# A change to a kernel

A Trainium2 kernel in Tile. Each change is traced through the code before it is run; then its result is given, and at the end why.

## The inputs

From the reference program:

~~~python
D_MODEL = 1024
BATCH = 1
SEQ = 256
DEPTH = 2
N_MIXERS = 3
N_HEADS = 8
HEAD_DIM = D_MODEL // N_HEADS
ROT_DIM = HEAD_DIM // 4
ROPE_THETA = 500000.0
MOBA_BLOCK = 256
MOBA_TOPK = 3
Q_CHUNK = 16
POOL_WINDOWS = (2, 4, 8, 16)
N_POOL_GROUPS = len(POOL_WINDOWS)
POOL_GROUP_DIM = D_MODEL // N_POOL_GROUPS
CONV_WIDTH = 3
D_FF = 4 * D_MODEL
NORM_EPS = 1e-6
NEG_INF = -1e30
CHUNK = 64
N_A_LAYERS = DEPTH // 2
N_B_LAYERS = DEPTH - N_A_LAYERS
MLA_HEADS = 8
Q_LORA = 384
KV_LORA = 256
NOPE_DIM = 128
ROPE_DIM = 64
V_DIM = 128
ROPE_THETA_2 = 10000.0
Q_BLOCK = 128
B_HEADS = 16
B_HEAD_DIM = 64
LEFT_CHUNKS = 8
BAND = (LEFT_CHUNKS + 1) * CHUNK
MAX_REL = 256
REL_TABLE = MAX_REL + CHUNK
D_FF_2 = -(-8 * D_MODEL // (3 * 256)) * 256
EPS = 1e-6
_drawn_inputs = setup_inputs
def setup_inputs(seed=0):
    out = dict(first_inputs(seed))
    for name, value in second_inputs(seed + 1).items():
        if name != "x":
            out[name + "_2"] = value
    return out
def setup_inputs(seed=0):
    import zlib
    import numpy as np
    out = dict(_drawn_inputs(seed))
    spreads = {}
    factors = {'norm_mix': 4.478, 'mla_g_q_2': 4.225, 'b_rel_table_2': 3.767}
    for name, (base, spread) in spreads.items():
        noise = np.random.default_rng([zlib.crc32(name.encode()), seed]).standard_normal(out[name].shape)
        drawn = base * np.exp(spread * noise) if base else spread * noise
        out[name] = __import__('jax').numpy.asarray(drawn.astype(out[name].dtype))
    for name, factor in factors.items():
        out[name] = (out[name] * factor).astype(out[name].dtype)
    return out
~~~

## The kernel

This version passes the check below. Parts that the changes do not touch are left out, as marked.

~~~python
import math
from collections import deque
from contextlib import ExitStack
import numpy as np
import concourse.bass as bass
import concourse.tile as tile
from concourse import mybir
F32 = mybir.dt.float32
R32 = mybir.dt.float32r
BF = mybir.dt.bfloat16
I32 = mybir.dt.int32
AF = mybir.ActivationFunctionType
OP = mybir.AluOpType
AX = mybir.AxisListType
P = 128
S = 256
D = 1024
KD = D // P
EPS = 1e-6
NEG = -1e30
FF1 = 4096
FF2 = 2816
KF2 = FF2 // P
SC1 = 1.0 / math.sqrt(128.0)
SC2 = 192.0 ** -0.5
SC3 = 64.0 ** -0.5
TWO_PI = 2.0 * math.pi
C1 = 6.28125
C2 = 0.0019350051879882812
C3 = TWO_PI - C1 - C2
MAGIC = 12582912.0
PI_SAFE = 3.1415925
ROWS = {"norm_mlp": (0, 16), "norm_final": (16, 8), "pool_scale": (24, 8), "attn_pre_g_2": (32, 16),
        "attn_post_g_2": (48, 16), "ffn_pre_g_2": (64, 16), "ffn_post_g_2": (80, 16),
        "kv_src_g_2": (96, 8), "mla_g_q_2": (104, 3), "mla_g_kv_2": (107, 2)}
NROWS = 109
WINDOWS = (2, 4, 8, 16)
NC_COLS = 3 * P + 4
POOL_T0 = P + 16
MLA_ORDER = (('ukv', 0), ('ukv', 1), ('ukv', 2), ('uq', 0), ('ukv', 3), ('uq', 1), ('uq', 2), ('uq', 3))
class Chunk:
    def __init__(self, key, k, c, parts, splits):
        self.key, self.k, self.c, self.parts = key, k, c, parts
        self.splits = [s if callable(s[0]) else (lambda t, s=s: t[:, s[0], s[1]],) * 2 for s in splits]
        self.raw = self.hi = self.lo = None
class Stream:
    def __init__(self, nc, pool, chunks, n_raw, n_split):
        self.nc, self.pool, self.chunks = nc, pool, chunks
        self.n_raw, self.n_split = n_raw, n_split
        self.di = self.sj = self.ss = self.used = self.freed = 0
        self.stop = None
    def dma(self):
        if self.di >= len(self.chunks):
            return
        c = self.chunks[self.di]
        c.raw = self.pool.tile([P, c.k, c.c], F32, name="raw", tag="raw", bufs=self.n_raw)
        for ks, cs, src in c.parts:
            self.nc.sync.dma_start(c.raw[:, ks, cs], src)
        self.di += 1
    def _split(self):
        c = self.chunks[self.sj]
        if self.ss == 0:
            c.hi = self.pool.tile([P, c.k, c.c], R32, name="hi", tag="hi", bufs=self.n_split)
            c.lo = self.pool.tile([P, c.k, c.c], R32, name="lo", tag="lo", bufs=self.n_split)
        dst, src = c.splits[self.ss]
        hi, lo, raw = dst(c.hi), dst(c.lo), src(c.raw)
        self.nc.scalar.activation(hi, raw, AF.Copy)
        self.nc.vector.tensor_sub(lo, raw, hi.bitcast(F32))
        self.ss += 1
# ... lines 70 to 74 left out
    def pump(self, n):
        while (n > 0 and self.sj < len(self.chunks) and self.sj < self.freed + self.n_split
               and (self.sj, self.ss) != self.stop):
            self._split()
            n -= 1
    def next(self, key, part=False):
        j = self.used
        c = self.chunks[j]
        assert c.key == key, (c.key, key)
        while self.sj <= j and not (part and (self.sj, self.ss) == self.stop):
            assert self.sj < self.freed + self.n_split, key
            self._split()
        self.used += 1
        return c
    def free(self, n=1):
        for c in self.chunks[self.freed:self.freed + n]:
            c.hi = c.lo = None
        self.freed += n
def build(tc, A, out, probe=None):
    nc = tc.nc
    with ExitStack() as ctx:
        cp = ctx.enter_context(tc.tile_pool(name="cp", bufs=1))
        wp = ctx.enter_context(tc.tile_pool(name="wp", bufs=1))
        rp = ctx.enter_context(tc.tile_pool(name="rp", bufs=1))
        sp = ctx.enter_context(tc.tile_pool(name="sp", bufs=1))
        pp = ctx.enter_context(tc.tile_pool(name="pp", bufs=1, space=bass.MemoryType.PSUM))
        _body(nc, tc, A, out, cp, wp, rp, sp, pp, probe)
def _chunks(A):
    full = slice(None)
    cs = []
    def add(key, w, k0, k, c0, c, splits=None):
        src = w[k0 * P:(k0 + k) * P, c0:c0 + c].rearrange("(k p) c -> p k c", p=P)
        if splits is None:
            h = (k + 1) // 2
            splits = [(slice(0, h), full), (slice(h, k), full)]
        cs.append(Chunk(key, k, c, [(full, full, src)], splits))
    wqkv = A["attn_w_qkv"][0]
    wr = wqkv.rearrange("(k p) c -> p k c", p=P)
    q4 = [(slice(2 * i, 2 * i + 2), full) for i in range(4)]
    cs.append(Chunk(("wv", 0), 8, 256, [(k, c, wr[:, k, 2048:2304]) for k, c in q4], q4))
    for c in range(1, 4):
        add(("wv", c), wqkv, 0, 8, 2048 + 256 * c, 256)
    for hp in range(4):
        add(("wq", hp), wqkv, 0, 8, 256 * hp, 256)
        add(("wk", hp), wqkv, 0, 8, 1024 + 256 * hp, 256)
    def rows2(key, w, nk):
        for c in range(nk // 2):
            add((key, c), w, 2 * c, 2, 0, 1024)
    rows2("wo", A["attn_w_o"][0], KD)
    def mlp(i):
        for c in range(16):
            add(("up", i, c), A["mlp_w_up"][i], 0, 8, 256 * c, 256)
        for mp in range(4):
            for q in range(4):
                add(("down", i, mp, q), A["mlp_w_down"][i], 8 * q, 8, 256 * mp, 256)
    mlp(0)
    pool = A["pool_w"][0].rearrange("g (k p) c -> p (g k) c", p=P)
    cs.append(Chunk("pool", 8, 256, [(full, full, pool)], [(slice(2 * g, 2 * g + 2), full) for g in range(4)]))
    mlp(1)
    wa = A["mla_w_a_2"][0]
# ... lines 135 to 137 left out
    cs.append(Chunk(("wa", 2), 8, 256,
                    [(full, slice(0, 128), war[:, :, 256:384]), (full, slice(128, 192), war[:, :, 640:704]),
                     (full, slice(192, 256), war[:, :, 640:704])],
                    [(slice(0, 4), full), (slice(4, 8), full)]))
    for key, hp in MLA_ORDER:
        if key == "ukv":
            add(("ukv", hp), A["mla_w_ukv_2"][0], 0, 2, 512 * hp, 512, [(full, full)])
            continue
        add(("uq", hp), A["mla_w_uq_2"][0], 0, 3, 384 * hp, 384,
            [(lambda t: t[:, :, 0:256].rearrange("p k (h c) -> p k h c", h=2),
              lambda t: t.rearrange("p k (h c) -> p k h c", h=2)[:, :, :, 0:128]),
             (lambda t: t[:, :, 256:384].rearrange("p k (h c) -> p k h c", h=2),
              lambda t: t.rearrange("p k (h c) -> p k h c", h=2)[:, :, :, 128:192])])
    rows2("mo", A["mla_w_o_2"][0], KD)
    def ffn_in(i):
        for c in range(11):
            add(("gate", i, c), A["ffn_w_gate_2"][i], 0, 8, 256 * c, 256)
            add(("fup", i, c), A["ffn_w_up_2"][i], 0, 8, 256 * c, 256)
    ffn_in(0)
    rows2("fdown", A["ffn_w_down_2"][0], KF2)
    wkv = A["w_kv_shared_2"]
    for c in range(4):
        add(("bv", c), wkv, 0, 8, 1024 + 256 * c, 256)
    for j in range(4):
        add(("bq", j), A["b_w_q_2"][0], 0, 8, 256 * j, 256)
        add(("bk", j), wkv, 0, 8, 256 * j, 256)
    rows2("bo", A["b_w_o_2"][0], KD)
    ffn_in(1)
    rows2("ldown", A["ffn_w_down_2"][1], KF2)
    return cs
def _body(nc, tc, A, out, cp, wp, rp, sp, pp, probe):
    mm = nc.tensor.matmul
    act = nc.scalar.activation
    tt = nc.vector.tensor_tensor
    stt = nc.vector.scalar_tensor_tensor
    def R(shape, dt=F32, name="r"):
        return rp.tile(shape, dt, name=name, tag="R", bufs=10)
    def scr(name, shape, dt=F32, bufs=2):
        return sp.tile(shape, dt, name=name, tag=name, bufs=bufs)
    def w1():
        return scr("w1", [P, S], bufs=6)
    def w2():
        return scr("w2", [P, 2, S], bufs=4)
    def acc():
        return pp.tile([P, 2, S], F32, name="acc", tag="acc", bufs=4)
    def ptile():
        return pp.tile([P, 512], F32, name="pt", tag="pt", bufs=2)
    def stile():
        return pp.tile([P, 512], F32, name="s", tag="s", bufs=2)
    def ch(t):
        return slice(t * P, (t + 1) * P)
    nc.scalar.preload_act_table(AF.Sin)
    ident = cp.tile([P, P], F32, name="ident")
    nc.scalar.dma_start(ident, A["consts"][:, 0:P])
    nmr = cp.tile([16, P], F32, name="nmr")
    nc.scalar.dma_start(nmr, A["norm_mix"].rearrange("l (k c) -> (l k) c", c=P))
    x_tok = R([P, 2, D], name="x_tok")
    for hf, q in ((0, nc.sync), (1, nc.scalar)):
        for t in range(2):
            hs = slice(512 * hf, 512 * hf + 512)
            q.dma_start(x_tok[:, t, hs], A["x"][0, ch(t), hs])
    st = Stream(nc, wp, _chunks(A), 4, 3)
    for _ in range(4):
        st.dma()
    cst = cp.tile([P, 2 * P + 4], F32, name="cst")
    nc.gpsimd.dma_start(cst, A["consts"][:, P:NC_COLS])
    tab = R([P, 6, S], name="tab1")
    cos2 = cp.tile([P, S], F32, name="cos2")
    sin2 = cp.tile([P, S], F32, name="sin2")
    rope_t = ((tab[:32, 0], tab[:32, 1]), (cos2, sin2))
    def load_pos(i):
        a, dst = A[("positions", "positions_2")[i]], rope_t[i][1]
        nc.gpsimd.dma_start(dst.bitcast(I32), bass.AP(tensor=a.tensor, offset=a.offset,
                                                      ap=[[0, dst.shape[0]], [1, S]]))
    load_pos(0)
    rows = cp.tile([P, P], F32, name="rows")
# ... lines 214 to 217 left out
    ones = cp.tile([P, 1], F32, name="ones")
    nc.vector.memset(ones, 1.0)
    nhalf = cp.tile([P, 4], F32, name="nhalf")
    nc.vector.memset(nhalf, -0.5)
    mone = cp.tile([P, 2], F32, name="mone")
    nc.vector.memset(mone, -1.0)
    xT = cp.tile([P, KD, S], F32, name="xT")
    hold = [False]
    evq = deque()
    threads = []
    def flush():
        while evq and not hold[0]:
            evq.popleft()()
    def advance(point):
        for th in list(threads):
            if th[1] != point:
                continue
            if th[2] > 1:
                th[2] -= 1
                continue
            try:
                w = next(th[0])
                th[1], th[2] = w if isinstance(w, tuple) else (w, 1)
            except StopIteration:
                threads.remove(th)
    def both():
        advance("pre")
        flush()
        advance("post")
        flush()
    def step(f, evac=None, pump=2):
        f()
        advance("pre")
        if pump:
            st.pump(1)
        if evac is not None:
            evq.append(evac)
        flush()
        advance("post")
        flush()
        st.pump(pump - 1)
    def pump_after(*ins):
        with ExitStack() as q:
            for i in ins:
                q.enter_context(tc.issue_after(i.ins))
            st.pump(1)
    def spawn(g, point="post", n=1):
        threads.append([g, point, n])
    def drain():
        while threads:
            both()
    def mmA(ps, c, X, wk, xk, ms, first, last=False, cols=None):
        n = len(wk)
        for i in range(n):
            for p, (w, x) in enumerate(((c.hi, X[0]), (c.lo, X[0]), (c.hi, X[1]))):
                for j, m in enumerate(ms):
                    mm(ps[:, m], w[:, wk[i], cols[j] if cols else ch(m)], x[:, xk[i], :],
                       start=first and i == 0 and j == 0 and p == 0,
                       stop=last and i == n - 1 and p == 2, skip_group_check=True)
    def mmB(outs, c, X, wk, xk, first, last=False, cols=slice(None), ts=(0, 1), each=False):
        n = len(wk)
        for i in range(n):
            for p, (w, x) in enumerate(((c.hi, X[0]), (c.lo, X[0]), (c.hi, X[1]))):
                for j, t in enumerate(ts):
                    r = mm(outs[t], x[:, xk[i], ch(t)], w[:, wk[i], cols],
                           start=first and i == 0 and (each or j == 0) and p == 0,
                           stop=last and i == n - 1 and p == 2, skip_group_check=True)
        return r
    def split_to(hi, lo, src, g):
        a = act(hi, src, AF.Copy, scale=g)
        return a, stt(lo, src, g, hi.bitcast(F32), op0=OP.mult, op1=OP.subtract)
    def sum_cols(ps, col, Ssum):
        s1 = Ssum.total()
        for t in range(2):
            mm(ps[:, col + t:col + t + 1], s1[:, ch(t)], ones, start=True, stop=True, skip_group_check=True)
    def rsqrt(o, v):
        nc.gpsimd.tensor_tensor(o, v, nhalf[:, :v.shape[-1]], op=OP.pow)
    def small(n):
        return sp.tile([P, n], F32, name="small", tag="small", bufs=16)
    def r_cols(Ssum):
        ps = ptile()
        sum_cols(ps, 0, Ssum)
        v = small(2)
        nc.vector.tensor_scalar(v, ps[:, 0:2], 1.0 / D, EPS, op0=OP.mult, op1=OP.add)
        r = small(2)
        rsqrt(r, v)
        return r
    def bcast(cols, dst, eng="act"):
        n = cols.shape[-1]
        for b in range(0, n, 4):
            ps = ptile()
            m = min(4, n - b)
            for i in range(m):
                nc.tensor.transpose(ps[:, ch(i)], cols[:, b + i:b + i + 1].to_broadcast([P, P]), ident)
            o = dst[:, b // 2:(b + m) // 2].rearrange("p a s -> p (a s)")
            if eng == "act":
                act(o, ps[:, :m * P], AF.Copy)
            else:
                nc.vector.tensor_copy(o, ps[:, :m * P])
    def rb_tile():
        return sp.tile([P, 1, S], F32, name="rb", tag="rb", bufs=2)
    def rchain(Ssum, res):
        Ssum.total()
        yield "post"
        r = r_cols(Ssum)
        yield "post"
        rb = rb_tile()
        bcast(r, rb)
        res["r"], res["rb"] = r, rb
        hold[0] = False
    class Sum:
        def __init__(self):
            self.t = None
            self.have = [False, False]
        def add(self, src, a, b, scale=None, last=False):
            kw = {} if scale is None else {"scale": scale}
            if self.t is None:
                self.t = sp.tile([P, 2, S], F32, name="ssum", tag="ssum", bufs=3)
            if not any(self.have[a:b]):
                act(self.t[:, a:b], src, AF.Square, **kw)
            else:
                assert all(self.have[a:b])
                q = w2()
                act(q[:, a:b], src, AF.Square, **kw)
                e = nc.vector if last else nc.gpsimd
                e.tensor_tensor(self.t[:, a:b], self.t[:, a:b], q[:, a:b], op=OP.add)
            for i in range(a, b):
                self.have[i] = True
        def total(self):
            if self.have[1]:
                tt(self.t[:, 0], self.t[:, 0], self.t[:, 1], OP.add)
                self.have[1] = False
            return self.t[:, 0]
    def new_x():
        return (R([P, KD, S], R32, "xh"), R([P, KD, S], R32, "xl"))
    def res_evac(c, ps, X, g, Ssum, a, b, scale=None):
        xs = xT[:, 2 * c + a:2 * c + b, :]
        tt(xs, ps[:, a:b], xs, OP.add)
        for m in range(2 * c + a, 2 * c + b):
            split_to(X[0][:, m], X[1][:, m], xT[:, m], g[:, m:m + 1])
        Ssum.add(xs, a, b)
    ps = ptile()
    nc.tensor.transpose(ps[:, :16], nmr, ident[:16, :16])
    gm = cp.tile([P, 16], F32, name="gm")
    nc.vector.tensor_copy(gm, ps[:, :16])
    X = new_x()
    xb = []
    def x_turn(kp):
        b = (ptile() if kp < 2 else stile()).rearrange("p (a s) -> p a s", a=2)
        xb.append(b)
        for i in range(2):
            for t in range(2):
                nc.tensor.transpose(b[:, i, ch(t)], x_tok[:, t, ch(2 * kp + i)], ident)
    def x_split(kp):
        for k in (2 * kp, 2 * kp + 1):
            q = split_to(X[0][:, k], X[1][:, k], xb[kp][:, k % 2], gm[:, k:k + 1])
        return q
# ... lines 375 to 407 left out
    rc1 = cp.tile([P, 2], F32, name="rc1")
# ... lines 409 to 437 left out
    identb = cp.tile([P, P], BF, name="identb")
    trib = cp.tile([P, P], BF, name="trib")
    blkb = cp.tile([P, P], BF, name="blkb")
    cols = cp.tile([P, P], F32, name="cols")
    ga = cp.tile([P, KD], F32, name="ga")
# ... lines 443 to 465 left out
    def gcol(name, layer=0):
        r0 = ROWS[name][0] + KD * layer
        return cols[:, r0:r0 + KD]
    spawn(setup(), "pre", 2)
    def exps(src0, src1, m):
        p = scr("p", [P, 384], bufs=4)
        l = small(4)
        act(p[:, 0:128], src0, AF.Exp, bias=m[:, 0:1], accum_out=l[:, 0:1])
        act(p[:, 128:384], src1, AF.Exp, bias=m[:, 1:2], accum_out=l[:, 1:2])
        return p, l
    def normalize(p, l):
        nc.gpsimd.tensor_tensor(l[:, 2:4], l[:, 0:2], mone, op=OP.pow)
        nc.gpsimd.tensor_scalar(p[:, 0:128], p[:, 0:128], l[:, 2:3], None, op0=OP.mult)
        nc.gpsimd.tensor_scalar(p[:, 128:384], p[:, 128:384], l[:, 3:4], None, op0=OP.mult)
    def neg_max(s):
        m = small(2)
        nc.vector.tensor_reduce(m[:, 0:1], s[:, 0:128], AX.X, OP.max, negate=True)
        nc.vector.tensor_reduce(m[:, 1:2], s[:, 128:384], AX.X, OP.max, negate=True)
        return m
    def p_transposed(p):
        pt = ptile()
        for i in range(3):
            nc.tensor.transpose(pt[:, ch(i)], p[:, ch(i)], ident)
        pT = scr("pT", [P, 384], bufs=2)
        act(pT, pt[:, :384], AF.Copy)
        return pT
    def pv(o, pT, v, cs):
        mm(o, v[:, 0, cs], pT[:, 0:256], start=True, stop=False, skip_group_check=True)
        mm(o[:, 128:256], v[:, 1, cs], pT[:, 256:384], start=False, stop=True, skip_group_check=True)
    def scores(s, pairs, mask):
        for q0, n, k in ((0, 128, 0), (128, 256, 128)):
            for i, (q, kk) in enumerate(pairs):
                mm(s[:, k:k + n], q[:, q0:q0 + 128], kk[:, :n], start=(i == 0),
                   stop=(mask is None and i == len(pairs) - 1), skip_group_check=True)
            if mask is not None:
                mm(s[:, k + n - 128:k + n], identb, mask, start=False, stop=True, skip_group_check=True)
    def head(pairs, mask, v, cs, O, h, done, late=1, when=lambda: True):
        while not when():
            yield "post"
        s = stile()
        scores(s, pairs, mask)
        m = neg_max(s)
        yield "pre"
        p, l = exps(s[:, 0:128], s[:, 128:384], m)
        yield "pre"
        normalize(p, l)
        yield "post", late
        pT = p_transposed(p)
        yield "post"
        o = ptile()
        pv(o[:, :S], pT, v, cs)
        act(O[0][:, h], o[:, :S], AF.Copy)
        tt(O[1][:, h], o[:, :S], O[0][:, h].bitcast(F32), OP.subtract)
        done.add(h)
    def wait_for(ready, k):
        while k not in ready:
            assert threads
            both()
    def proj_features(key, O, ready, evac):
        bs = [acc() for _ in range(4)]
        for c in range(3):
            w = st.next((key, c))
            for kk in range(2):
                k = 2 * c + kk
                wait_for(ready, k)
                def f():
                    for i, b in enumerate(bs):
                        mmA(b, w, O, [kk], [k], [0, 1], k == 0, cols=[ch(2 * i), ch(2 * i + 1)])
                step(f)
            st.free()
        w = st.next((key, 3))
        for k in (6, 7):
            wait_for(ready, k)
        for i, b in enumerate(bs):
            step(lambda: mmA(b, w, O, [0, 1], [6, 7], [0, 1], False, True, cols=[ch(2 * i), ch(2 * i + 1)]),
                 lambda i=i, b=b: evac(i, b, 0, 2), pump=0 if i else 2)
        st.free()
        flush()
    def full(b):
        return b.rearrange("p a s -> p (a s)")
    def proj_tokens(key, get, nk, ready, after, tail=1):
        bs = [[full(acc()) for _ in range(2)] for _ in range(2)]
        def f(w, ks, outs, first, last):
            for i, k in enumerate(ks):
                X_, xk = get(k)
                for p_, (w_, x_) in enumerate(((w.hi, X_[0]), (w.lo, X_[0]), (w.hi, X_[1]))):
                    for t, n in outs:
                        mm(bs[t][n], x_[:, xk, ch(t)], w_[:, k % 2, 512 * n:512 * n + 512],
                           start=first and i == 0 and p_ == 0, stop=last and i == len(ks) - 1 and p_ == 2,
                           skip_group_check=True)
        nch = nk // 2
        al = [(t, n) for t in range(2) for n in range(2)]
        for c in range(nch - tail):
            w = st.next((key, c))
            for k in (2 * c, 2 * c + 1):
                if ready is not None:
                    wait_for(ready, k)
                step(lambda: f(w, [k], al, k == 0, False))
            st.free()
        if ready is not None:
            for k in range(2 * (nch - tail), nk):
                wait_for(ready, k)
        ws = [st.next((key, c)) for c in range(nch - tail, nch)]
        if tail == 1:
            st.stop = (st.used + 1, 1)
        for t, n in al:
            for c, w in zip(range(nch - tail, nch), ws):
                step(lambda: f(w, [2 * c, 2 * c + 1], [(t, n)], False, c == nch - 1),
                     (lambda t=t: after(t, n, bs[t])) if c == nch - 1 else None, pump=0 if t else 2)
        st.free(tail)
        flush()
# ... lines 577 to 579 left out
    O = (R([P, KD, S], R32, "oh"), R([P, KD, S], R32, "ol"))
    def v_evac(b, c, rc):
        for t in range(2):
            act(v[:, t, 256 * c:256 * c + 256], b[:, t], AF.Copy, scale=rc[:, t:t + 1])
    K4 = ([0, 1, 2, 3], [4, 5, 6, 7])
    step(lambda: mmB(outs0, w0, X, [6, 7], [6, 7], False, True), lambda: v_evac(b0, 0, rc1))
    st.free()
    for c in range(1, 4):
# ... lines 588 to 593 left out
    def rope_evac(b, dst, hp, which):
        a, bb = tabs[which]
        d = dst[:, 2 * hp:2 * hp + 2]
        tt(d, b, a[:, None, :].to_broadcast([P, 2, S]), OP.mult)
        sh = w2()[:32]
        nc.vector.stream_shuffle(sh, b[:32], mask=[(q + 16) % 32 for q in range(32)])
        tt(sh, sh, bb[:, None, :].to_broadcast([32, 2, S]), OP.mult)
        tt(d[:32], d[:32], sh, OP.add)
    ready = set()
    for hp in range(4):
        for key, dst, which in (("wq", qT, "q"), ("wk", kT, "k")):
            w = st.next((key, hp))
            b = acc()
            for hf in range(2):
                step(lambda: mmA(b, w, X, K4[hf], K4[hf], [0, 1], hf == 0, hf == 1),
                     (lambda b=b, dst=dst, which=which: rope_evac(b, dst, hp, which)) if hf else None)
            st.free()
        for i in range(2):
            h = 2 * hp + i
            spawn(head([(qT[:, h], kT[:, h])], trib, v, ch(h), O, h, ready, 1 + (hp==0)), "post", 2 + i)
    X = new_x()
    Ss = Sum()
    g = gcol("norm_mlp", 0)
    proj_features("wo", O, ready, lambda c, b, a, e: res_evac(c, b, X, g, Ss, a, e))
    del v, qT, kT, O
    def dump(name):
        if probe and name in probe:
            nc.sync.dma_start(probe[name], xT)
    dump("x_attn")
    def bc2(rb):
        return rb[:, 0:1, :].to_broadcast([P, 2, S])
    def mlp(i, X, Ss, outer, evac_down):
        H = [[R([P, KD, S], R32, n) for _ in range(4)] for n in ("hh", "hl")]
        res = {}
        hold[0] = True
        def up_evac(b, c):
            t = w2()
            stt(t, b, 0.0, bc2(res["rb"]), op0=OP.max, op1=OP.mult)
            q = w2()
            act(q, t, AF.Square)
            hi = H[0][c // 4][:, 2 * (c % 4):2 * (c % 4) + 2]
            lo = H[1][c // 4][:, 2 * (c % 4):2 * (c % 4) + 2]
            act(hi, q, AF.Copy)
            tt(lo, q, hi.bitcast(F32), OP.subtract)
        c0 = 0
        if outer is not None:
            ws = [st.next(("up", i, 0)), st.next(("up", i, 1), part=True)]
            bs = [acc(), acc()]
            for k in range(KD):
                q = outer(k)
                for c in range(2):
                    mmA(bs[c], ws[c], X, [k], [k], [0, 1], k == 0, k == KD - 1)
                if k == 1:
                    st.stop = None
                if k in (1, 4, 6):
                    pump_after(*q)
            st.free(2)
            for c in range(2):
                evq.append(lambda c=c: up_evac(bs[c], c))
            c0 = 2
        spawn(rchain(Ss, res), "pre", 2 + (i == 0))
        for c in range(c0, 16):
            w = st.next(("up", i, c))
            b = acc()
            for hf in range(2):
                step(lambda: mmA(b, w, X, K4[hf], K4[hf], [0, 1], hf == 0, hf == 1),
                     (lambda b=b, c=c: up_evac(b, c)) if hf else None)
            st.free()
        flush()
        for mp in range(4):
            bs = [acc(), acc()] if mp == 3 else [acc()] * 2
            b = bs[0]
            for q in range(4):
                w = st.next(("down", i, mp, q))
                Hq = (H[0][q], H[1][q])
                if mp == 3 and q == 3:
                    for m in range(2):
                        step(lambda: mmA(bs[m], w, Hq, list(range(8)), list(range(8)), [m], False, True),
                             lambda b=bs[m], m=m: evac_down(3, b, m, m + 1))
                else:
                    for hf in range(2):
                        step(lambda: [mmA(bs[m[0]], w, Hq, K4[hf], K4[hf], m, q == 0 and hf == 0, q == 3 and hf == 1)
                                      for m in (([0], [1]) if mp == 3 else ([0, 1],))],
                             (lambda b=b, mp=mp: evac_down(mp, b, 0, 2)) if hf and q == 3 else None)
                st.free()
        flush()
    class NextX:
        def __init__(self):
            self.x = None
        def get(self):
            if self.x is None:
                self.x = new_x()
            return self.x
    load_pos(1)
    spawn(rope(1, x_last), "pre", 12)
    nx = NextX()
    Sp = Sum()
    g_pool = gm[:, 8:16]
    mlp(0, X, Ss, None, lambda c, b, a, e: res_evac(c, b, nx.get(), g_pool, Sp, a, e))
    dump("x_mlp0")
    X = nx.get()
    pw = R([P, 4, POOL_T0 + P], name="pw")
    nc.gpsimd.dma_start(pw, A["poolmat"].rearrange("p (g c) -> p g c", g=4))
    zt = R([P, 2, D], name="zt")
    w = st.next("pool")
    st.stop = (st.used + 1, 1)
    zb = [acc() for _ in range(4)]
    for gi in range(4):
        mmB([zb[gi][:, 0], zb[gi][:, 1]], w, X, [2 * gi, 2 * gi + 1], [2 * gi, 2 * gi + 1], True, True)
        st.pump(1 if gi < 2 else 0)
        if gi == 2:
            rp_ = r_cols(Sp)
    st.free()
    for gi in range(4):
        for t in range(2):
            z = zt[:, t, 256 * gi:256 * gi + 256]
            if t and gi < 2:
                nc.vector.tensor_scalar(z, zb[gi][:, t], rp_[:, t:t + 1], None, op0=OP.mult)
            else:
                act(z, zb[gi][:, t], AF.Copy, scale=rp_[:, t:t + 1])
    ls = gcol("pool_scale")
    X = new_x()
# ... lines 716 to 718 left out
    def pool_tile(m):
        gi = m // 2
        b = ptile()
        mm(b[:, :POOL_T0], zt[:, 0, ch(m)], pw[:, gi, :POOL_T0], start=True, stop=False, skip_group_check=True)
        mm(b[:, P:S], zt[:, 1, ch(m)], pw[:, gi, POOL_T0:], start=False, stop=True, skip_group_check=True)
        stt(xT[:, m], b[:, :S], ls[:, m:m + 1], xT[:, m], op0=OP.mult, op1=OP.add)
        queue[0] = split_to(X[0][:, m], X[1][:, m], xT[:, m], g1[:, m:m + 1])
        Ss.add(xT[:, m:m + 1], m % 2, m % 2 + 1)
    def pool_outer(k):
        if k == 0:
            pool_tile(0)
            pool_tile(1)
            pool_tile(2)
        elif k + 2 < KD:
            pool_tile(k + 2)
        return queue[0]
    nx = NextX()
    S0, S1 = Sum(), None
    S1 = Sum()
    gf = gcol("norm_final")
    def last_evac(c, b, a, e):
        res_evac(c, b, nx.get(), ga, S0, a, e)
        for m in range(2 * c + a, 2 * c + e):
            S1.add(xT[:, m:m + 1], m % 2, m % 2 + 1, scale=gf[:, m:m + 1])
    mlp(1, X, Ss, pool_outer, last_evac)
    del zt, pw
    dump("x_b1")
    X = nx.get()
    ch_, cl_ = R([P, 5, S], R32, "ch"), R([P, 5, S], R32, "cl")
    CQ = (ch_, cl_)
    Sq, Skv = Sum(), Sum()
    krr = w1()
    krs = w1()
    gq, gkv = cols[:, 104:107], cols[:, 107:109]
    col8 = cp.tile([P, 8], F32, name="col8")
    tab2 = R([P, KD, S], name="tab2")
    rb8 = tab2[:, 0:4]
    def chain_a():
        S0.total()
        S1.total()
        yield "post"
        ps = ptile()
        sum_cols(ps, 0, S0)
        sum_cols(ps, 2, S1)
        v = small(2)
# ... lines 764 to 772 left out
        tt(col8[:, 2:4], col8[:, 2:4], col8[:, 0:2], OP.mult)
        yield "post"
    spawn(chain_a(), "pre", 2)
    def wa_evac(b, c):
        for i in range(2 if c < 2 else 1):
            m = (3 + i, i, 2)[c]
            g_ = gkv[:, i:i + 1] if c == 0 else gq[:, m:m + 1]
            split_to(ch_[:, m], cl_[:, m], b[:, i], g_)
        if c < 2:
            (Skv, Sq)[c].add(b, 0, 2)
        else:
            Sq.add(b[:, 0:1], 0, 1, last=True)
            nc.vector.tensor_copy(krr, b[:, 1])
            for q in range(4):
                act(krs[32 * q:32 * q + 32], b[32 * (q ^ 1):32 * (q ^ 1) + 32, 1], AF.Copy)
    def chain_r(Ssum, width, o, n):
        Ssum.total()
        yield "post"
        ps = ptile()
        sum_cols(ps, 0, Ssum)
# ... lines 793 to 798 left out
        tt(o, u[:, 2:4], col8[:, 2:4], OP.mult)
        yield "post", n
    def chain_kv():
        yield from chain_r(Skv, 256, col8[:, 4:6], 1)
        bcast(col8[:, 0:6], rb8[:, 0:3])
    def chain_q():
        yield from chain_r(Sq, 384, col8[:, 6:8], 2)
        nc.vector.tensor_scalar(col8[:, 6:8], col8[:, 6:8], SC2, None, op0=OP.mult)
        bcast(col8[:, 6:8], rb8[:, 3:4])
        tt(rq["cq"], cos2, rb8[:, 3], OP.mult)
        tt(rq["sq"], sin2, rb8[:, 3], OP.mult)
        rq["free"] = True
        hold[0] = False
        yield "pre"
        tt(krr, krr, cos2, OP.mult)
        tt(krs, krs, sin2, OP.mult)
        tt(krr, krr, krs, OP.add)
        last = tt(krr, krr, rb8[:, 1], OP.mult)
        rq["roped"] = True
        yield "pre"
        for k in range(KD):
            with tc.issue_after(last.ins):
                stt(xT[:, k], xT[:, k], gf[:, k:k + 1], rb8[:, 0], op0=OP.mult, op1=OP.mult)
            if k % 2:
                yield "pre"
    rq = {"kr": krr, "cq": tab2[:, 6], "sq": tab2[:, 7]}
    for c in range(3):
        w = st.next(("wa", c))
# ... lines 827 to 830 left out
        if c == 0:
            spawn(chain_kv(), "pre", 2)
        st.free()
    del X
    spawn(chain_q(), "pre", 2)
    v = R([P, 2, D], name="v2")
    kn = R([P, KD, S], name="kn")
    qn = R([P, KD, S], name="qn")
    qr = R([P, KD, S], name="qr")
    O = (R([P, KD, S], R32, "oh2"), R([P, KD, S], R32, "ol2"))
    for h in range(KD):
        z = slice(64, 128) if h % 2 == 0 else slice(0, 64)
        nc.gpsimd.memset(qr[z, h], 0.0)
    def kn_evac(b, hp):
        tt(kn[:, 2 * hp:2 * hp + 2], b, bc2(rb8[:, 2:3]), OP.mult)
    def v2_evac(b, hp):
        for t in range(2):
            act(v[:, t, 256 * hp:256 * hp + 256], b[:, t], AF.Copy, scale=col8[:, 4 + t:5 + t])
    def qn_evac(b, hp):
        tt(qn[:, 2 * hp:2 * hp + 2], b, bc2(rb8[:, 3:4]), OP.mult)
    def qr_evac(b, hp):
        sw = w1()
        qc = w1()
        for q in range(4):
            act(sw[32 * q:32 * q + 32], b[32 * (q ^ 1):32 * (q ^ 1) + 32, 0], AF.Copy)
        tt(qc, b[:, 0], rq["cq"], OP.mult)
        tt(sw, sw, rq["sq"], OP.mult)
        for i in range(2):
            z = slice(64 * i, 64 * i + 64)
            tt(qr[z, 2 * hp + i], qc[z], sw[z], OP.add)
    def up_kv(hp):
        w = st.next(("ukv", hp))
        wv = [w_.rearrange("p k (h c) -> p k h c", h=2) for w_ in (w.hi, w.lo)]
        wv = type("W", (), {"hi": wv[0][:, :, :, 128:256], "lo": wv[1][:, :, :, 128:256]})()
        bk_, bv_ = acc(), acc()
        def f():
            mmA(bk_, w, CQ, [0, 1], [3, 4], [0, 1], True, True, cols=[slice(0, 128), slice(256, 384)])
            for i in range(2):
                for t in range(2):
                    for p_, (a_, x_) in enumerate(((wv.hi, ch_), (wv.hi, cl_), (wv.lo, ch_))):
                        mm(bv_[:, t], x_[:, 3 + i, ch(t)], a_[:, i], start=(i == 0 and t == 0 and p_ == 0),
                           stop=(i == 1 and p_ == 2), skip_group_check=True)
        def e():
            kn_evac(bk_, hp)
            v2_evac(bv_, hp)
        step(f, e)
        st.free()
    have = set()
    def up_q(hp):
        w = st.next(("uq", hp))
        bq_, br_ = acc(), acc()
        def f():
            mmA(bq_, w, CQ, [0, 1, 2], [0, 1, 2], [0, 1], True, True)
            mmA(br_, w, CQ, [0, 1, 2], [0, 1, 2], [0], True, True, cols=[slice(256, 384)])
        def e():
            qn_evac(bq_, hp)
            qr_evac(br_, hp)
            have.add(hp)
        if hp == 0 and "free" not in rq:
            hold[0] = True
        step(f, e)
        st.free()
        for i in range(2):
            h = 2 * hp + i
            spawn(head([(qn[:, h], kn[:, h]), (qr[:, h], rq["kr"])], blkb, v, ch(h), O, h, ready,
                       when=lambda: hp in have and "roped" in rq), "post", 1 + i)
    ready = set()
    for key, hp in MLA_ORDER:
        (up_kv if key == "ukv" else up_q)(hp)
    Y_act = [None]
    def y_rows():
        Y = R([P, 2, D], name="Y")
        qs = [small(4), small(4)]
        def after(t, n, b):
            q = qs[t]
            j = w2().rearrange("p a s -> p (a s)")
            act(j, b[n], AF.Square, accum_out=q[:, n:n + 1])
            if n == 0:
                nc.vector.tensor_scalar(q[:, 2:3], q[:, 0:1], 1.0 / D, EPS, op0=OP.mult, op1=OP.add)
                return
            stt(q[:, 2:3], q[:, 1:2], 1.0 / D, q[:, 2:3], op0=OP.mult, op1=OP.add)
            rsqrt(q[:, 3:4], q[:, 2:3])
            for h in range(2):
                hs = slice(256 * h, 256 * h + 256)
                Y_act[0] = act(Y[:, t, hs], b[0][:, hs], AF.Copy, scale=q[:, 3:4])
            nc.vector.tensor_scalar(Y[:, t, 512:1024], b[1], q[:, 3:4], None, op0=OP.mult)
        return Y, after
    def post_norm(Y, gp, ops, S2, per_k):
        def turn(kp):
            b = (ptile() if kp < 2 else stile()).rearrange("p (a s) -> p a s", a=2)
            for t in range(2):
                for i in range(2):
                    nc.tensor.transpose(b[:, i, ch(t)], Y[:, t, ch(2 * kp + i)], ident)
            return b
        bs = [turn(0), turn(1)]
        def res(k):
            return stt(xT[:, k], bs[k // 2][:, k % 2], gp[:, k:k + 1], xT[:, k], op0=OP.mult, op1=OP.add)
        first = res(0)
        for k in range(KD):
            if k + 1 < KD:
                res(k + 1)
            for g_, X_ in ops:
                a_, d_ = split_to(X_[0][:, k], X_[1][:, k], xT[:, k], g_[:, k:k + 1])
            S2.add(xT[:, k:k + 1], 0, 1)
            per_k(k)
            if k < 2:
# ... lines 937 to 941 left out
    Y, after = y_rows()
    proj_tokens("mo", lambda k: (O, k), KD, ready, after)
    del v, kn, qn, qr, O, ch_, cl_, CQ, tab2, rb8
    def ffn_in(i, X, Y, gp, g):
        H = [[R([P, KD if j < 2 else KF2 - 16, S], R32, n) for j in range(3)] for n in ("fh", "fl")]
        res = {}
        S2 = Sum()
        def gate_evac(b):
            s_ = w2()
            tt(s_, b, bc2(res["rb"]), OP.mult)
            act(s_, s_, AF.Silu)
            res["s"] = s_
        def up_evac(b, c):
            u = w2()
            tt(u, b, bc2(res["rb"]), OP.mult)
            tt(u, u, res["s"], OP.mult)
            hi, lo = [h[c // 4][:, 2 * (c % 4):2 * (c % 4) + 2] for h in H]
            act(hi, u, AF.Copy)
            tt(lo, u, hi.bitcast(F32), OP.subtract)
        ws = [st.next(("gate", i, 0)), st.next(("fup", i, 0), part=True)]
        bs = [acc(), acc()]
        def per_k(k):
            for w_, b in zip(ws, bs):
                mmA(b, w_, X, [k], [k], [0, 1], k == 0, k == KD - 1)
        post_norm(Y, gp, [(g, X)], S2, per_k)
        st.free(2)
        hold[0] = True
        evq.append(lambda: gate_evac(bs[0]))
        evq.append(lambda: up_evac(bs[1], 0))
        spawn(rchain(S2, res), "pre", 1)
        for c in range(1, 11):
            for key, ev in (("gate", lambda b, c: gate_evac(b)), ("fup", up_evac)):
                w = st.next((key, i, c))
                b = acc()
                for hf in range(2):
                    step(lambda: mmA(b, w, X, K4[hf], K4[hf], [0, 1], hf == 0, hf == 1),
                         (lambda b=b, c=c, ev=ev: ev(b, c)) if hf else None)
                st.free()
        flush()
        return H
    def h_get(H):
        return lambda k: ((H[0][k // 8], H[1][k // 8]), k % 8)
    X = new_x()
    H = ffn_in(0, X, Y, gcol("attn_post_g_2", 0), gcol("ffn_pre_g_2", 0))
    dump("x_mla")
    del X, Y
    Y, after = y_rows()
    proj_tokens("fdown", h_get(H), KF2, None, after)
    del H
    XA, XB = new_x(), new_x()
    S2 = Sum()
    ws = [st.next(("bv", 0)), st.next(("bv", 1), part=True)]
    bs = [acc(), acc()]
    def bv_k(k):
        for c in range(2):
            mmB([bs[c][:, 0], bs[c][:, 1]], ws[c], XA, [k], [k], k == 0, k == KD - 1)
    post_norm(Y, gcol("ffn_post_g_2", 0), [(gcol("kv_src_g_2"), XA)], S2, bv_k)
    def second_x():
        g_ = gcol("attn_pre_g_2", 1)
        for k in range(KD):
            split_to(XB[0][:, k], XB[1][:, k], xT[:, k], g_[:, k:k + 1])
            if k % 2:
                yield "pre"
    spawn(second_x(), "pre")
    dump("x_l0")
    st.free(2)
    del Y
    res = {}
    hold[0] = True
    v = R([P, 2, D], name="v3")
    def v3_evac(b, c):
        for t in range(2):
            act(v[:, t, 256 * c:256 * c + 256], b[:, t], AF.Copy, scale=res["r"][:, t:t + 1])
    for c in range(2):
        evq.append(lambda b=bs[c], c=c: v3_evac(b, c))
    spawn(rchain(S2, res), "pre", 1)
    rel = A["rel_rev"]
    kz = R([P, KD, S], name="kz")
    Tl = kz[:, 4:8]
    kz = [kz[:, 2 * i:2 * i + 2] for i in range(2)]
    Tt = R([P, 2, 4, S], name="Tt")
    T = [Tt[:, j % 2] for j in range(4)]
    def load_T(j):
        if j == 0:
            nc.gpsimd.memset(Tl[0:64, :, 192:256], NEG)
        for q in range(4):
            n = 192 if q < 2 else 256
            nc.sync.dma_start(Tl[32 * q:32 * q + 32, :, 0:n],
                                bass.AP(tensor=rel.tensor, offset=rel.offset + 1280 * j + 97 - 32 * q,
                                        ap=[[1, 32], [320, 4], [1, n]]))
    def turn_T(j):
        nc.vector.stream_shuffle(T[j], Tl, mask=[31 - i for i in range(32)])
# ... lines 1034 to 1042 left out
    O = (R([P, KD, S], R32, "oh3"), R([P, KD, S], R32, "ol3"))
    qz = R([P, 2, 4, S], name="qz")
    qz = [qz[:, i] for i in range(2)]
    for i in range(2):
        for h in range(4):
            z = slice(64, 128) if h % 2 == 0 else slice(0, 64)
            nc.gpsimd.memset(qz[i][z, h], 0.0)
    r3 = {}
    def q3_evac(b, j):
        if "q" not in r3:
            r3["q"] = sp.tile([P, 1, S], F32, name="rbq", tag="rbq", bufs=1)
            nc.vector.tensor_scalar(r3["q"], res["rb"], SC3, None, op0=OP.mult)
        q = qz[j % 2]
        for i in range(2):
            z = slice(64 * i, 64 * i + 64)
            tt(q[z, i:4:2], b[z], r3["q"][z, 0:1, :].to_broadcast([64, 2, S]), OP.mult)
    def k3_evac(b, j):
        tt(kz[j % 2], b, bc2(res["rb"]), OP.mult)
    pvb = {}
    def head3(j, h, done):
        q, k = qz[j % 2], kz[j % 2]
        s = stile()
        scores(s, [(q[:, h], k[:, h // 2])], None)
        p = scr("p", [P, 384], bufs=4)
        m = small(4)
        Th = T[j][:, h]
        nc.vector.tensor_tensor_reduce(p[:, 0:128], s[:, 0:128], Th[:, 128:256], 1.0, -3e38, OP.add, OP.max, m[:, 0:1])
        nc.vector.tensor_tensor_reduce(p[:, 128:384], s[:, 128:384], Th, 1.0, -3e38, OP.add, OP.max, m[:, 1:2])
        nc.vector.tensor_scalar(m[:, 2:4], m[:, 0:2], -1.0, None, op0=OP.mult)
        yield "pre"
        l = small(4)
        act(p[:, 0:128], p[:, 0:128], AF.Exp, bias=m[:, 2:3], accum_out=l[:, 0:1])
        act(p[:, 128:384], p[:, 128:384], AF.Exp, bias=m[:, 3:4], accum_out=l[:, 1:2])
        yield "pre"
        normalize(p, l)
        yield "post"
        pT = p_transposed(p)
        yield "post"
        gh = 4 * j + h
        o = ptile()
        z = slice(64 * (h % 2), 64 * (h % 2) + 64)
        vs = slice(64 * gh, 64 * gh + 64)
        mm(o[z, 0:256], v[:, 0, vs], pT[:, 0:256], start=True, stop=False, skip_group_check=True)
        mm(o[z, 128:256], v[:, 1, vs], pT[:, 256:384], start=False, stop=True, skip_group_check=True)
        act(O[0][z, gh // 2], o[z, 0:256], AF.Copy)
        tt(O[1][z, gh // 2], o[z, 0:256], O[0][z, gh // 2].bitcast(F32), OP.subtract)
        pvb[gh // 2] = pvb.get(gh // 2, 0) + 1
        if pvb[gh // 2] == 2:
            done.add(gh // 2)
    ready = set()
    for j in range(4):
        for key, Xj, ev in (("bq", XB, q3_evac), ("bk", XA, k3_evac)):
            w = st.next((key, j))
            b = acc()
            for hf in range(2):
                step(lambda: mmA(b, w, Xj, K4[hf], K4[hf], [0, 1], hf == 0, hf == 1),
                     (lambda b=b, j=j, ev=ev: ev(b, j)) if hf else None)
            st.free()
        turn_T(j)
        if j < 3:
            load_T(j + 1)
        for h in range(4):
            spawn(head3(j, h, ready), "post", 1 + (h if j < 3 else h // 2))
    del XA, XB
    Y, after = y_rows()
    proj_tokens("bo", lambda k: (O, k), KD, ready, after)
    del v, O, T, Tt, Tl, qz, kz
    X = new_x()
    gB = R([P, D], name="gB")
    a = A["ffn_post_g_2"]
    nc.gpsimd.dma_start(gB, bass.AP(tensor=a.tensor, offset=a.offset + D, ap=[[0, P], [1, D]]))
    H = ffn_in(1, X, Y, gcol("attn_post_g_2", 1), gcol("ffn_pre_g_2", 1))
    dump("x_l1a")
    del X, Y
    xt = R([P, 2, D], name="xt")
    def back():
        for t in range(2):
            for kq in range(2):
                ps = ptile()
                for i in range(4):
                    nc.tensor.transpose(ps[:, ch(i)], xT[:, 4 * kq + i, ch(t)], ident)
                act(xt[:, t, 512 * kq:512 * kq + 512], ps, AF.Copy)
                yield "post"
    spawn(back())
    fg = R([P, 2, D], name="fg")
    qs = [small(4), small(4)]
    def finish(t, n, b):
        q = qs[t]
        ns = slice(512 * n, 512 * n + 512)
        j = w2().rearrange("p a s -> p (a s)")
        act(j, b[n], AF.Square, accum_out=q[:, n:n + 1])
# ... lines 1134 to 1139 left out
        tt(fg[:, t, ns], b[n], gB[:, ns], OP.mult)
        for dq, ns in ((nc.sync, slice(0, 384)), (nc.scalar, slice(384, 768)), (nc.sync, slice(768, 1024))):
            stt(xt[:, t, ns], fg[:, t, ns], q[:, 3:4], xt[:, t, ns], op0=OP.mult, op1=OP.add)
            dq.dma_start(out[0, ch(t), ns], xt[:, t, ns])
    proj_tokens("ldown", h_get(H), KF2, None, finish, tail=3)
    assert not threads
_INS = ["x", "positions", "norm_mix", "norm_mlp", "attn_w_qkv", "attn_w_o", "pool_w", "pool_scale",
# ... lines 1147 to 1173 left out
def _arrays(inputs):
    arrays = {n: np.ascontiguousarray(inputs[n]) for n in _INS}
    arrays["rel_rev"] = np.ascontiguousarray(np.asarray(inputs["b_rel_table_2"])[0, :, ::-1])
    arrays["consts"], arrays["poolmat"] = _consts()
    return arrays
def kernel(**inputs):
    import concourse.bacc as _bacc
    from concourse.bass_utils import run_bass_kernel_spmd as _run
    nc = _bacc.Bacc("TRN2", target_bir_lowering=False, num_devices=1)
    arrays = {f"in_{n}_dram": a for n, a in _arrays(inputs).items()}
    aps = {n[3:-5]: nc.dram_tensor(n, a.shape, mybir.dt.from_np(a.dtype), kind="ExternalInput").ap()
           for n, a in arrays.items()}
    out = nc.dram_tensor("out_0_dram", (1, S, D), F32, kind="ExternalOutput").ap()
    with tile.TileContext(nc) as tc:
        build(tc, aps, out)
    r = _run(nc, [arrays], core_ids=[0])
    return r.results[0]["out_0_dram"]
~~~

## The check

Each version is built for the chip and then run in the instruction-level simulator with its race detector on. The run must end, and the outputs must be finite and agree with the reference within bounds. A version can fail by a data race, a semaphore race, a deadlock, NaN or inf, wrong values, a read of memory that it has not written, or a refusal by the build. The simulator fills memory that was never written with NaN and refuses most reads of bytes that still belong to an earlier tile. Tile gives a tile its slot at its first write; tiles of one tag take their slots in the order in which the code first writes them, while other ready work may be reordered; a deadlock over slots is found when the kernel is built. The race detector takes semaphore waits and drains, with what follows from them, as order. Queue order serves between TensorE's matmuls and transposes, except in the row-tile case below; on another engine it does not order a compute instruction's write after an earlier compute instruction's read, whatever the distance. It also counts as data races, when nothing orders them, two engines on one PSUM bank and 32-partition quadrant, reads included; two matmuls from different row tiles of one tiling mode into one bank and quadrant; and two Pool instructions in which different Q7 cores both read or both write the same 16 partitions, the cores being counted from each operand's start partition. A wait on an engine's compute instruction covers its earlier compute instructions. Most reads of SBUF or PSUM bytes last written under another tensor's name are refused, padding included.

## Change 1, to the kernel above

~~~diff
--- before.py
+++ after.py
@@ -37,7 +37,7 @@
 WINDOWS = (2, 4, 8, 16)
 NC_COLS = 3 * P + 4
 POOL_T0 = P + 16
-MLA_ORDER = (('ukv', 0), ('ukv', 1), ('ukv', 2), ('uq', 0), ('ukv', 3), ('uq', 1), ('uq', 2), ('uq', 3))
+MLA_ORDER = (('ukv', 0), ('uq', 0), ('ukv', 1), ('uq', 1), ('ukv', 2), ('uq', 2), ('ukv', 3), ('uq', 3))
 class Chunk:
     def __init__(self, key, k, c, parts, splits):
         self.key, self.k, self.c, self.parts = key, k, c, parts
@@ -893,7 +893,7 @@
         for i in range(2):
             h = 2 * hp + i
             spawn(head([(qn[:, h], kn[:, h]), (qr[:, h], rq["kr"])], blkb, v, ch(h), O, h, ready,
-                       when=lambda: hp in have and "roped" in rq), "post", 1 + i)
+                       when=lambda: hp in have and "roped" in rq), "post", 1)
     ready = set()
     for key, hp in MLA_ORDER:
         (up_kv if key == "ukv" else up_q)(hp)
~~~

### Trace

1. Hunk 1 reorders `MLA_ORDER` to ukv0, uq0, ukv1, uq1, ukv2, uq2, ukv3, uq3. `_chunks` and the call loop both read it. It touches the tags raw, hi, lo and acc, the evacuation queue, and the step at which `chain_q` lifts `hold`. Hunk 2 spawns both heads of a pair at `"post", 1` instead of `1 + i`. It touches the tags s (2 slots), small (16), p (4) and pt (2).

2. Stream keys. `for key, hp in MLA_ORDER` builds the chunks and the same tuple drives `up_kv`/`up_q`, so `assert c.key == key` holds on each trip. Each uq keeps its own shape (3 by 384) and its own splits. This closes.

3. Do a head's operands exist under the new order? `up_kv(hp)` precedes `up_q(hp)` for each hp and `evq` is first in, first out. Hence `have.add(hp)` runs after `kn_evac` and `v2_evac` of that hp. Head h reads v columns 128h to 128h+127, written by chunk hp = h // 2. Closed by `when=lambda: hp in have and "roped" in rq`.

4. `chain_kv` is spawned after wa chunk 0 and needs a few steps. ukv0 is still the first user of `rb8[:, 2:3]`, so hunk 1 leaves that order alone.

5. `chain_q` by hand; parts of `chain_r` are left out, and only its printed yields are counted.
 - Step ukv0: count 2 to 1; its evacuation is emitted, as `hold` is False.
 - Step uq0: "free" is absent, so `hold[0] = True`. At "pre" the chain does `Ssum.total()`; at "post" it does `sum_cols` and yields "post", 2. Heads 0 and 1 are spawned.
 - Step ukv1: its evacuation is held; the chain counts 2 to 1; heads 0 and 1 find `when()` false and yield "post".
 - Step uq1: matmuls into acc tiles 7 and 8. At "post" the chain does its bcast, sets "free" and clears `hold`; the flush then emits the evacuations of uq0, ukv1 and uq1. So `have` = {0, 1}. Heads 2 and 3 are spawned at "post", 1.

6. Does acc deadlock? Tiles 7 and 8 take slots of uq0 or ukv1, whose evacuations are emitted after the uq1 matmuls; that of uq0 depends on `chain_q`'s transposes, also on TensorE. Those transposes need pt and col8, no acc tile, and other ready work may be scheduled ahead of a matmul that has no slot. The evacuation needs w1 and w2-free operands (`sw`, `qc` from w1, 6 slots) and nothing of uq1. No cycle follows here.

7. Step ukv2. At "pre", `chain_q` sets `rq["roped"]`. At "post", `advance` walks the thread list: heads 0, 1, 2 and 3 all have count 1 and `when()` is true for each. In this one sweep each runs `s = stile()`, `scores`, `m = neg_max(s)` and yields "pre". The code order of first writes is s0, m0, s1, m1, s2, m2, s3, m3. Only at "pre" of step uq2 does `exps` of head 0 come, whose first write to its own `l = small(4)` is through `accum_out=l[:, 0:1]`.

8. Can s2 get a slot? Tag s has `bufs=2`, held by s0 and s1. s0 is released after its last reader, `act(p[:, 0:128], src0, AF.Exp, ...)` and its companion in `exps`. That instruction writes l0, a tile of tag small. Both `neg_max` and `exps` draw from the same tag, and its tiles are first written in code order, so l0 comes after m2 and m3.
 The chain is: l0 after m2; m2 reads s2 after `scores`; s2 needs s0's slot; s0 is freed by the `exps` that first writes l0. This is a cycle. Having 16 small slots does not help, since the order is what binds.

9. Did the staggering prevent this before? In the old order uq0 is the fourth step and "roped" comes in the fifth. Head 0 starts at that step's "post", head 1 one step later; head 0's `exps` is emitted at the "pre" between them, and head 2 starts at the next "post", after l0 and l1. There m2 follows l0 in code, so no cycle existed.

10. Does an unprinted yield in `chain_r` alter this? A later "roped" only lets at least the same four heads wait on `when()`, and they would still start in one sweep. The cycle remains.

11. Weighing: operands and stream order hold, and the acc pressure resolves. The s/small cycle is fixed by code order, met on every schedule, and arises while slots are assigned, before any simulation. The forecast is a deadlock found at build.

Verdict before the run: it deadlocks (chance of passing: 5 in 100).

### Result

The version deadlocked.

~~~text
DeadlockException: Deadlock detected!
Tile s_6052 (needed by I-6053, InstMatmult from kernel.py::498) is waiting for a slot of tag 's' (without tag= or offset=, a tile's tag is its name) of pool 'pp' (bufs=2); all of that tag's slots are held by s_6032, s_6042.
Tile hi_6426 (needed by I-6428, InstActivation from kernel.py::67) is waiting for a slot of tag 'hi' (without tag= or offset=, a tile's tag is its name) of pool 'wp' (bufs=3); all of that tag's slots are held by hi_6178, hi_6272, hi_6338.
Tile raw_6444 (needed by I-6445, InstDMACopy from kernel.py::58) is waiting for a slot of tag 'raw' (without tag= or offset=, a tile's tag is its name) of pool 'wp' (bufs=4); all of that tag's slots are held by raw_6136, raw_6231, raw_6309, raw_6376.
If the tiles on a line above must be live at the same time, raise bufs= for their tag or give some of them another tag.
  line 1187, in kernel: with tile.TileContext(nc) as tc:
~~~

## Trying a fix

Steps 7 and 8 found it: s_6052 is s2, needed by `scores` at line 498; s_6032 and s_6042 are s0 and s1. The hi and raw waits likely follow. Counts restored to `1 + i` run out before `when()` holds, so the repair gates head starts instead.

~~~diff
--- before.py
+++ after.py
@@ -500,7 +500,9 @@
             if mask is not None:
                 mm(s[:, k + n - 128:k + n], identb, mask, start=False, stop=True, skip_group_check=True)
+    live = set()
     def head(pairs, mask, v, cs, O, h, done, late=1, when=lambda: True):
-        while not when():
+        while len(live) >= 2 or not when():
             yield "post"
+        live.add(h)
         s = stile()
         scores(s, pairs, mask)
@@ -508,4 +510,5 @@
         yield "pre"
         p, l = exps(s[:, 0:128], s[:, 128:384], m)
+        live.remove(h)
         yield "pre"
         normalize(p, l)
~~~

Heads 0 and 1 start together, their `exps` come at the next "pre", and only then do heads 2 and 3 write s2, s3, m2 and m3. So l0 precedes m2. By code order at most four p tiles are live and each pt and pT tile is released before its reuse. The message names no acc wait, which supports step 6. The remaining risk is a fault later in the MLA phase that the deadlock hid. Chance of passing: 88 in 100.

The patched version passed the check.

The run confirms that a gate of two open heads ends the deadlock with both hunks kept; not run on a chip. The patch cures the fault for the check and gives up only the four-head start. "Counts restored to `1 + i` run out" is too wide: by the printed yields of `chain_r`, part of which is left out, head 3's would not, though heads 0 to 2 would still start together. `head3` stays ungated, spaced by its spawn counts. That the hi and raw waits follow is a guess.

## Why change 1 failed

The rule is the check's: tiles of one tag are first written in code order. At most two heads may therefore take an `s` tile before the `exps` that frees the first slot. Before the change, the late place of uq0 together with `1 + i` spaced the starts. The link through `small` rests on that rule; of the tags `s` and `small`, the message names only the `s` shortage.

On a chip. The build stops while the instructions are being ordered, so no program exists and nothing reaches a chip.

The trace in hindsight. No correction touches the deciding steps, 7 and 8, which hold. Step 5 counted only the printed yields of `chain_r`, and step 10 argued past the hidden ones; the ten-id spacing of the score tiles shows that at least three heads did start together. Step 6's doubt is settled: no acc tile is among those waiting, and the patched version passed in the changed order. The message does not itself confirm the link through `small`, and the pass, which also keeps a third head from asking for an `s` tile early, does not isolate it.

To carry over. When a change reorders steps that count down generator threads, list which threads a shared readiness flag releases in one sweep, and compare the tiles they request with the tag's `bufs`. Then check whether freeing a slot needs a later first write in another tag those same threads use. A spawn count that runs out before the flag is set spaces nothing; a gate on open tiles does.
